# A change to a kernel

A Trainium2 kernel in raw Bass. Each change is traced through the code before it is run; then its result is given, and at the end why.

## The inputs

From the reference program:

~~~python
D_MODEL = 1024
BATCH = 1
SEQ = 512
DEPTH = 1
GRID_W = 64
CTX_LEN = 256
N_HEADS = 16
Q_RANK = 256
KV_RANK = 128
NOPE_DIM = 64
ROPE_DIM = 32
V_DIM = 64
ROPE_THETA = 10000.0
Q_BLOCK = 128
ATTN_SCALE = (NOPE_DIM + ROPE_DIM) ** -0.5
CONV_CH = D_MODEL
CONV_WIDTH = 31
CONV_HALF = CONV_WIDTH // 2
P_HEADS = 8
N_KEYS = 128
N_EXPERTS = N_KEYS * N_KEYS
P_DK = 256
P_TOPK = 16
P_CHUNK = 128
EPS = 1e-6
OFF_Q = 0
OFF_KV = Q_RANK
OFF_CONV = Q_RANK + KV_RANK + ROPE_DIM
OFF_GATE = OFF_CONV + 2 * CONV_CH
N_IN = OFF_GATE + 2 * D_MODEL
DEPTH_2 = 2
N_MIXERS = 2
N_A = (DEPTH_2 + 1) // 2
N_B = DEPTH_2 // 2
A_HEADS = 16
A_QK_DIM = 64
A_V_DIM = 64
A_KV_RANK = 256
IDX_HEADS = 8
IDX_DIM = 64
TOPK_MAX = 256
A_SPLITS = [A_HEADS * A_QK_DIM,
            A_HEADS * A_QK_DIM + A_KV_RANK,
            A_HEADS * A_QK_DIM + A_KV_RANK + IDX_HEADS * IDX_DIM,
            A_HEADS * A_QK_DIM + A_KV_RANK + IDX_HEADS * IDX_DIM + IDX_DIM]
A_IN = A_SPLITS[-1] + IDX_HEADS
def setup_inputs(seed=0):
    out = dict(first_inputs(seed))
    for name, value in second_inputs(seed + 1).items():
        if name != "x":
            out[name + "_2"] = value
    return out
def setup_inputs(seed=0):
    import zlib
    import numpy as np
    out = dict(_drawn_inputs(seed))
    spreads = {}
    factors = {'ctx': 3.555,
     'norm1_g': 5.769,
     'q_norm_g': 8.0,
     'kv_norm_g': 8.0,
     'conv_b': 6.969,
     'conv_ln_g': 5.741,
     'conv_ln_b': 8.0,
     'ada_b_2': 3.517,
     'a_kv_norm_2': 8.0,
     'b_subln_2': 8.0}
    for name, (base, spread) in spreads.items():
        noise = np.random.default_rng([zlib.crc32(name.encode()), seed]).standard_normal(out[name].shape)
        drawn = base * np.exp(spread * noise) if base else spread * noise
        out[name] = __import__('jax').numpy.asarray(drawn.astype(out[name].dtype))
    for name, factor in factors.items():
        out[name] = (out[name] * factor).astype(out[name].dtype)
    return out
~~~

## The kernel

This version passes the check below. Parts that the changes do not touch are left out, as marked.

~~~python
from contextlib import ExitStack
import numpy as np
import concourse.bass as bass
from concourse import mybir
F32 = mybir.dt.float32
F32R = mybir.dt.float32r
U32 = mybir.dt.uint32
ACT = mybir.ActivationFunctionType
ALU = mybir.AluOpType
AX = mybir.AxisListType
P = 128
D = 1024
KC = D // P
T = 512
TC = 256
TB = T // P
KEYS = T + TC
HEADS = 16
PAIRS = HEADS // 2
NOPE, ROPE, VD = 64, 32, 64
QK = NOPE + ROPE
CONV_W = 31
HALF_W = CONV_W // 2
# ... lines 24 to 37 left out
BUCKETS = 32
GRID_W = 64
# ... lines 40 to 45 stand in the diff
R_MLA = R_GATE + 4
R_WO = R_MLA + 2
# ... lines 48 to 51 left out
R_G = R_UP + 5
R_UV = R_G + 9
# ... lines 54 to 61 left out
CHUNK_ROUNDS = NK // RING
EARLY = 20
# ... lines 64 to 70 stand in the diff
                  ("q_norm_g", 2), ("kv_norm_g", 1), ("conv_w", 8 * CONV_W), ("conv_b", 8),
                  ("conv_ln_g", 8), ("conv_ln_b", 8), ("final_g", 8), ("ln_g", 32), ("ln_b", 32),
# ... lines 73 to 76 left out
BIAS_Z = 640
# ... lines 78 to 82 left out
def build(nc, w_all, w_mods, w_modr, c_rows, x_t, ctx_t, pack, trig, trig_q, sub_keys, rel_bias, bias_hot, b_lambda, out):
# ... lines 84 to 86 left out
    bias_row_dram = nc.dram_tensor("bias_row_scratch", [HEADS, P, BIAS_Z], F32)
    bias_rows = bias_row_dram.ap()
    with ExitStack() as ctx:
        def sem(name):
            return ctx.enter_context(nc.semaphore(name))
        base = (nc.sbuf_base + 127) // 128 * 128
        def at(kb, name, shape, dt=F32):
            return nc.alloc_sbuf_tensor_at(name, shape, dt, offset=base + int(kb * 1024))
        raw = [at(4 * j, f"raw{j}", [P, 8, P]) for j in range(RING)]
# ... lines 96 to 102 stand in the diff
        sq = [at(104 + 2 * j, f"sq{j}", [P, T]) for j in range(2)]
        root = at(108, "root", [P, T])
        rinv = at(110, "rinv", [P, T])
        t_sb = [at(112 + 2 * j, f"t_sb{j}", [P, T]) for j in range(2)]
        f_sb = [at(116 + 2 * j, f"f_sb{j}", [P, T]) for j in range(2)]
        pk = at(120, "pk", [P, PACK])
        ident = at(122.5, "ident", [P, P])
        ones = at(123, "ones", [P, P])
        MOD = at(123.5, "MOD", [P, MOD_UP, 2])
        MODX = at(123.625, "MODX", [P, MODX_N])
# ... lines 113 to 119 left out
        cvec = at(124.6875, "cvec", [P, 8, 4])
        shift = at(124.8125, "shift", [P, 8])
        iota = at(125, "iota", [P, P])
        S = 125.5
        ypad = at(S, "ypad", [P, KC, T + 2 * HALF_W])
        KT = [[at(S + kb + 3 * m, f"KT{x}_{m}", [P, KEYS]) for m in range(2)] for x, kb in enumerate((17, 70))]
        CQH = at(S + 23, "CQH", [P, 2, T], F32R)
        CQL = at(S + 27, "CQL", [P, 2, T], F32R)
        CKH = at(S + 31, "CKH", [P, KEYS], F32R)
        CKL = at(S + 34, "CKL", [P, KEYS], F32R)
        trig_sb = at(S + 37, "trig_sb", [P, T])
        CX = at(S + 39, "CX", [P, KC, TC])
        CH = at(S + 47, "CH", [P, KC, TC], F32R)
        CL = at(S + 55, "CL", [P, KC, TC], F32R)
        cqT = at(S + 63, "cqT", [P, 2, T])
        ckvT = at(S + 67, "ckvT", [P, KEYS])
        sig = [at(S + 70 + 2 * j, f"sig{j}", [P, T]) for j in range(2)]
        QT = [[at(kb + 2 * m, f"QT{x}_{m}", [P, T]) for m in range(2)] for x, kb in enumerate((S + 39, 107))]
# ... lines 138 to 143 stand in the diff
        gate_sb = at(S + 33, "gate_sb", [P, KC, T])
        VH = at(S + 49, "VH", [P, KC, T], F32R)
# ... lines 146 to 162 left out
        crow = at(S + 76, "crow", [P, D])
# ... lines 164 to 176 left out
        KVH = at(S, "KVH", [P, 2, T], F32R)
        KVL = at(S + 4, "KVL", [P, 2, T], F32R)
# ... lines 179 to 207 left out
        ps = ctx.enter_context(nc.psum_tensor("ps", [P, 8, T], F32))
        psf = ps[:].rearrange("p b t -> p (b t)")
        def bank(b, n=T):
            return psf[:, b * T:b * T + n]
        def col(name, k=0, n=1):
            c = _cols[name] + k
            return pk[:, c:c + n]
        consts_in = sem("consts_in")
        x_in, ctx_in = sem("x_in"), sem("ctx_in")
        landed = [sem(f"landed{j}") for j in range(RING)]
# ... lines 218 to 224 stand in the diff
        sq_done, sq_used, sums_done, root_done, rinv_done = (
            sem("sq_done"), sem("sq_used"), sem("sums_done"), sem("root_done"), sem("rinv_done"))
        norm_t, norm_f, norm_lo = sem("norm_t"), sem("norm_f"), sem("norm_lo")
        centred = sem("centred")
        x_made = sem("x_made")
        in_evac_a, in_evac_d = sem("in_evac_a"), sem("in_evac_d")
        sig_done, glu_done = sem("sig_done"), sem("glu_done")
        gate_free = sem("gate_free")
        gate_out = [sem(f"gate_out{j}") for j in range(2)]
# ... lines 234 to 270 left out
        def meet(e, who, tally):
            tally["meet"] += 1
            e.drain().then_inc(met[who], 1)
            for n in met:
                if n != who:
                    e.wait_ge(met[n], tally["meet"])
        def split_hi(act, r, j):
            act.wait_ge(landed[j], 16 * r + 16)
            if not (isinstance(r, int) and r == 0):
                act.wait_ge(unit_done, RING * r + j + 1 - RING)
            nc.scalar.activation(w_hi[j][:], raw[j][:], ACT.Copy).then_inc(hi_done, 1)
        def split_lo(dve, r, j):
            dve.wait_ge(hi_done, RING * r + j + 1)
            nc.vector.tensor_tensor(w_lo[j][:], raw[j][:], w_hi[j][:].bitcast(F32),
                                    ALU.subtract).then_inc(lo_done, 1)
        def ahead(r, j):
            return (r, j + AHEAD) if j + AHEAD < RING else (r + 1, j + AHEAD - RING)
        def hi_ahead(act, r, j):
            split_hi(act, *ahead(r, j))
        def lo_ahead(dve, r, j):
            split_lo(dve, *ahead(r, j))
        def product(slot, weight_tiles, out_ap, rhs_pairs, start=True, stop=True):
            last = None
            n = len(weight_tiles)
            for x, (k, (rh, rl)) in enumerate(zip(weight_tiles, rhs_pairs)):
                nc.tensor.matmul(out_ap, w_hi[slot][:, k, :], rh, start=start and x == 0, stop=False)
                nc.tensor.matmul(out_ap, w_hi[slot][:, k, :], rl, start=False, stop=False)
                last = nc.tensor.matmul(out_ap, w_lo[slot][:, k, :], rh, start=False,
                                        stop=stop and x == n - 1)
            return last
        def slab(h, l, lo=0, n=8):
            return [(h[:, k, :], l[:, k, :]) for k in range(lo, lo + n)]
        def pe_unit(pe, r, j, b, pairs, start=True, stop=True):
            pe.wait_ge(lo_done, RING * r + j + 1)
            return product(j, range(8), bank(b), pairs, start, stop)
        def pe_fresh(pe, tl, r, j, b, pairs):
            pe.wait_ge(lo_done, RING * r + j + 1)
            for k in range(8):
                tl["lo"] += 1
# ... lines 310 to 320 stand in the diff
                    ready(k)
                if tl["sq"] >= 2:
                    act.wait_ge(sq_used, tl["sq"] - 1)
                nc.scalar.activation(sq[tl["sq"] % 2][:, 0:w], src(k), ACT.Square).then_inc(sq_done, 1)
                tl["sq"] += 1
# ... lines 326 to 334 stand in the diff
            nc.tensor.matmul(bank(b, w), ones[:], sq[tl["sq"] % 2][:, 0:w], start=(k == 0),
                             stop=(k == n - 1)).then_inc(sq_used, 1)
            tl["sq"] += 1
        def act_root(act, tl, n, w, e, b=4):
            act.wait_ge(sq_used, tl["sq"])
            if tl["root"]:
                act.wait_ge(rinv_done, tl["root"])
# ... lines 342 to 366 stand in the diff
                dve_low(dve, tl, hi, lo, n - 1, w)
        def act_affine(act, tl, n, w, func, a, b, hi=None, dst=None, k0=0):
            for k in range(k0, k0 + n):
                g = tl["f"]
                act.wait_ge(norm_t, tl["t"] + 1)
                if hi is not None:
                    if tl["lo"] >= 2:
                        act.wait_ge(norm_lo, tl["lo"] - 1)
# ... lines 375 to 386 left out
        def pe_mean(pe, tl, src, k, made=False, b=5):
# ... lines 388 to 390 left out
            mm = nc.tensor.matmul(bank(b), ones[:], src(k), start=(k == 0), stop=(k == KC - 1))
# ... lines 392 to 394 left out
        def dve_centre(dve, tl, src, b=5):
# ... lines 396 to 399 left out
            for k in range(KC):
                nc.vector.tensor_tensor(src(k), src(k), rinv[:], ALU.subtract).then_inc(centred, 1)
# ... lines 402 to 410 left out
        def pe_dense8(pe, r0, evac, pairs, tl=None):
            for n in range(8):
                if n >= 4:
                    pe.wait_ge(evac, n - 3)
                pe_unit(pe, r0 + n // 4, n % 4, n % 4, pairs).then_inc(unit_done, 1)
# ... lines 416 to 421 left out
        def _(sp):
            def weights(r, j):
                sp.wait_ge(lo_done, RING * r + j + 1 - RING)
# ... lines 425 to 460 stand in the diff
                for u, x in ((7, 2), (8, None), (9, 3), (10, None), (11, 4), (12, 5), (13, 6), (14, 7), (15, 8),
# ... lines 462 to 468 stand in the diff
                    weights(r, j)
            for u in range(3 * RING + 1):
                weights(R_DSA_IN + u // RING, u % RING)
# ... lines 472 to 478 left out
            for k in range(KC):
                sp.wait_ge(norm_f, NORM_TILES - KC + k + 1)
                sp.dma_start(out[:, k, :], X[:, k, :]).then_inc(out_done, 16)
            sp.wait_ge(out_done, 16 * KC)
        @block.gpsimd
        def _(pool):
# ... lines 485 to 523 left out
            for a in range(2):
                if a:
                    pool.wait_ge(unit_done, RING * R_DIFF)
                for p in range(PAIRS):
                    for m in range(2):
                        if p >= 2:
                            pool.wait_ge(att[a]["mx"], 8 * (p - 1))
                        src = bass.AP(bias_row_dram, (2 * p + m) * P * BIAS_Z + P - 1,
# ... lines 532 to 689 left out
        def act_mlp(act, tl, a, r0):
            sc, L = nc.scalar, mlp[a]
            for i in range(2):
                for n in range(16):
# ... lines 694 to 697 left out
                    sc.activation(t_sb[n % 2][:], bank(j), ACT.Relu).then_inc(L["free"], 1)
                    act.wait_ge(L["sq"], 16 * i + n + 1)
                    sc.activation(HH[:, n, :], f_sb[n % 2][:], ACT.Copy).then_inc(L["hh"], 1)
                for n in range(16):
                    hi_ahead(act, r0 + i * 8 + 4 + n // 4, n % 4)
        @block.scalar
# ... lines 704 to 762 stand in the diff
                if k == 0:
                    sc.activation(KT[x][0][0:NOPE, 0:T], psf[0:NOPE, b * T:b * T + T], ACT.Copy)
                    ins = sc.activation(KT[x][1][0:NOPE, 0:T], psf[NOPE:P, b * T:b * T + T], ACT.Copy)
# ... lines 766 to 786 left out
            def turned(t, x):
# ... lines 788 to 791 left out
                sc.activation(PT[:, 3 * x:3 * x + 3, b * P:(b + 1) * P],
                              bank(4 + x, 3 * P).rearrange("p (c k) -> p c k", c=3), ACT.Copy).then_inc(tp_evac, 1)
            def heads_out(p):
# ... lines 795 to 801 stand in the diff
                p, n = t // 8, t % 8
# ... lines 803 to 1011 left out
        def dve_mod(dve, slot, times, at_col):
            dve.wait_ge(mod_landed[slot], 16 * times)
            nc.vector.scalar_tensor_tensor(mod_in[slot][:], mod_in[slot][:], 1.0, crow[:], ALU.mult, ALU.mult,
                                           accum_out=at_col).then_inc(modx_used, 1)
# ... lines 1016 to 1252 left out
        def dve_mlp(dve, tl, a, r0):
# ... lines 1254 to 1257 left out
            for i in range(2):
# ... lines 1259 to 1268 left out
                for n in range(16):
                    lo_ahead(dve, r0 + i * 8 + 4 + n // 4, n % 4)
                    if n % 2:
# ... lines 1272 to 1275 left out
                        else:
                            v.tensor_tensor(Y2[:, d, :], Y2[:, d, :], bank(4 + d % 4), ALU.add).then_inc(L["acc"], 1)
                            dve.drain()
                            v.scalar_tensor_tensor(X[:, d, :], Y2[:, d, :], gain[:, d, 1:2], X[:, d, :],
                                                   ALU.mult, ALU.add).then_inc(x_made, 1)
            dve.drain()
        @block.vector
# ... lines 1283 to 1290 stand in the diff
            dve.drain()
# ... lines 1292 to 1320 stand in the diff
                    y = ypad[:, c, t:t + T]
                    acc = f_sb[t % 2]
                    if t == 0:
                        dve.wait_ge(tap_done, 32 * c)
                        ins = v.tensor_scalar(acc[:], y, w, pk[:, bass.ds(c + _cols["conv_b"], 1)],
                                              ALU.mult, ALU.add)
                    elif t == 1:
                        ins = v.tensor_scalar(acc[:], y, w, None, ALU.mult)
                    else:
                        dve.wait_ge(tap_done, 32 * c + t - 1)
                        ins = v.scalar_tensor_tensor(acc[:], y, w, acc[:], ALU.mult, ALU.add)
                    ins.then_inc(tap_done, 1)
# ... lines 1333 to 1369 stand in the diff
                v.scalar_tensor_tensor(t_sb[1][0:NOPE], ps[NOPE:P, b, :], SCALE1, trig2[NOPE:P], ALU.mult, ALU.mult)
                dve.drain()
                for m in range(2):
                    rows = slice(ROPE * m, ROPE * m + ROPE)
                    ins = v.tensor_tensor(QT[p % 2][m][NOPE:QK], t_sb[0][rows], t_sb[1][rows], ALU.add)
                ins.then_inc(gen_out, 1)
# ... lines 1376 to 1384 left out
                                ALU.mult).then_inc(p_done, 1)
# ... lines 1386 to 1399 stand in the diff
            for t in range(BLOCKS):
                p, n = t // 8, t % 8
                more = p + 1 < PAIRS
# ... lines 1403 to 1432 stand in the diff
            meet(dve, "dve", tl)
            yk = lambda k: ypad[:, k, 0:T]
# ... lines 1435 to 1454 left out
            for n in range(8):
# ... lines 1456 to 1463 left out
                v.tensor_tensor(Mg[:, n, :], Mg[:, n, :], f_sb[0][:], ALU.add).then_inc(pw_evac, 1)
                if n:
                    merged_low(n - 1)
            merged_low(7)
# ... lines 1468 to 1476 stand in the diff
            meet(dve, "dve", tl)
# ... lines 1478 to 1517 left out
            def summed(q, x, r=None):
# ... lines 1519 to 1522 left out
                    dve.wait_ge(acc_mm, 14 * q + (x - x // 8 + 1))
# ... lines 1524 to 1531 stand in the diff
            def in_lo(r, c):
                lo_ahead(dve, r, c)
                n = MODX_N - 8 + RING * (r - R_DSA_IN) + c
                dve_mod(dve, n % 2, n // 2 + 1, MODX[:, n:n + 1])
            dve.wait_ge(crow_done, 2)
# ... lines 1537 to 1898 left out
        def pe_mlp(pe, tl, a, r0):
            L, main = mlp[a], slab(RH, RL)
            for i in range(2):
                for n in range(16):
                    if 16 * i + n >= RING:
                        pe.wait_ge(L["free"], 16 * i + n + 1 - RING)
                    if i == 0 and n == 0:
                        pe_fresh(pe, tl, r0, 0, 0, main).then_inc(unit_done, 1)
                    else:
                        pe_unit(pe, r0 + i * 8 + n // 4, n % 4, n % 4, main).then_inc(unit_done, 1)
# ... lines 1909 to 1919 left out
        def _(pe):
# ... lines 1921 to 1956 stand in the diff
                if p:
                    pe.wait_ge(gen_out, 8 * p + k)
                if k == 0:
                    pe.wait_ge(lo_done, RING * R_MLA + p + 1)
# ... lines 1961 to 1977 left out
            def scores(t):
# ... lines 1979 to 1986 left out
                mm(bank(o + 1, TC), q, KT[p % 2][m][0:QK, T:KEYS], start=True, stop=True).then_inc(s_done, 1)
# ... lines 1988 to 1995 left out
            def values(h, x):
# ... lines 1997 to 2002 left out
                for c in range(3 * x, 3 * x + 3):
                    ins = mm(ps[VD * m:VD * m + VD, 6, :], Vk[p % 2][:, c, VD * m:VD * m + VD],
# ... lines 2005 to 2011 stand in the diff
                p, n = t // 8, t % 8
# ... lines 2013 to 2023 left out
                if n == 0 and p:
                    piece(p, 7, 7)
                if n and p + 1 < PAIRS:
                    piece(p + 1, n - 1, 7)
# ... lines 2028 to 2034 stand in the diff
                    pe.wait_ge(wo_evac, n - 3)
                pe_unit(pe, R_WO + n // 4, n % 4, n % 4, main).then_inc(unit_done, 1)
# ... lines 2037 to 2039 left out
            for n in range(8):
# ... lines 2041 to 2044 left out
                if n == 0:
                    pe_fresh(pe, tl, R_PW, 0, 0, slab(VH, VL)).then_inc(unit_done, 1)
                else:
                    pe_unit(pe, R_PW + n // 4, n % 4, n % 4, slab(VH, VL)).then_inc(unit_done, 1)
# ... lines 2049 to 2054 left out
            for n in range(1, 8):
# ... lines 2056 to 2059 left out
                pe_unit(pe, R_OUT + n // 4, n % 4, n % 4, main).then_inc(unit_done, 1)
# ... lines 2061 to 2218 left out
def kernel(**inputs):
# ... lines 2220 to 2222 left out
    def tiles(w):
        n = w.shape[1] // P
        return w.reshape(8, P, n, P).transpose(2, 1, 0, 3)
# ... lines 2226 to 2274 left out
    stream.append(np.stack([tiles(wb[:, D * x:D * (x + 1)]) for x in (1, 2, 0)], 1).reshape(24, P, 8, P))
    stream.append(tiles(a["b_w_o_2"][0]))
    stream += mlp_units(1)
# ... lines 2278 to 2284 stand in the diff
        return np.ascontiguousarray(v.reshape(-1, P).T)
    cs = [a["c"].reshape(8, P), a["c_ctx"].reshape(8, P), a["c_2"].reshape(8, P), a["c_2"].reshape(8, P)]
# ... lines 2287 to 2292 left out
    arrays = {
# ... lines 2294 to 2297 left out
        "pack": pack, "trig": rope_tables(), "trig_q": rope_tables()[np.repeat([2, 2, 3, 3], 32) * 32 + np.tile(np.arange(32), 4)],
# ... lines 2299 to 2310 left out
~~~

## The check

Each version is built for the chip and then run in the instruction-level simulator with its race detector on. The run must end, and the outputs must be finite and agree with the reference within bounds. A version can fail by a data race, a semaphore race, a deadlock, NaN or inf, wrong values, a read of memory that it has not written, or a refusal by the build. The simulator fills memory that was never written with NaN and refuses most reads of bytes that still belong to an earlier tile. The race detector takes semaphore waits and drains, with what follows from them, as order. Queue order serves between TensorE's matmuls and transposes, except in the row-tile case below; on another engine it does not order a compute instruction's write after an earlier compute instruction's read, whatever the distance. It also counts as data races, when nothing orders them, two engines on one PSUM bank and 32-partition quadrant, reads included; two matmuls from different row tiles of one tiling mode into one bank and quadrant; and two Pool instructions in which different Q7 cores both read or both write the same 16 partitions, the cores being counted from each operand's start partition. A wait on an engine's compute instruction covers its earlier compute instructions. Most reads of SBUF or PSUM bytes last written under another tensor's name are refused, padding included.

## Change 1, to the kernel above

~~~diff
--- before.py
+++ after.py
@@ -40,6 +40,7 @@
 RING = 4
 AHEAD = 3
 BLOCKS = 8 * PAIRS
+EARLY_CONV = 5 * (CONV_W + 1)
 R_IN = 0
 R_CONV = 1
 R_GATE = R_CONV + 4
@@ -64,7 +65,8 @@
 LATE = CHUNK_ROUNDS - EARLY
 MOD_UP = 16
 MODX_N = 32 + 96
-MLA_MODS = 32
+MLA_MODS = 24
+FIRST_MODS = 32
 _cols = {}
 _at = 0
 for _name, _n in [("c", 8 * 4), ("b_mod", 48), ("ada_b", 96), ("norm1_g", 8), ("norm2_g", 8),
@@ -96,7 +98,7 @@
         w_hi = [at(16 + 4 * j, f"w_hi{j}", [P, 8, P], F32R) for j in range(RING)]
         w_lo = [at(32 + 4 * j, f"w_lo{j}", [P, 8, P], F32R) for j in range(RING)]
         mod_in = [at(48 + 4 * j, f"mod_in{j}", [P, D]) for j in range(2)]
-        mod_up = [at(kb, f"mod_up{j}", [P, 8, 8, P]) for j, kb in enumerate((16, 72))]
+        mod_up = [at(kb, f"mod_up{q}", [P, 2, MOD_UP * P]) for q, kb in enumerate((72, 88, 125.5 + 17, 125.5 + 63))]
         X = at(56, "X", [P, KC, T])
         RH = at(72, "RH", [P, KC, T], F32R)
         RL = at(88, "RL", [P, KC, T], F32R)
@@ -138,6 +140,8 @@
         VT = at(S + 43, "VT", [P, KEYS])
         Vk = [at(kb, f"Vk{x}", [P, 6, P]) for x, kb in enumerate((S + 46, 104))]
         trig2 = at(S + 80, "trig2", [P, T])
+        mrow = at(S + 47, "mrow", [P, MOD_UP * P])
+        rinvc = at(S + 79, "rinvc", [P, TC])
         Pm = [at(S + kb, f"Pm{j}", [P, KEYS]) for j, kb in enumerate((49, 52, 67))]
         PT = at(S + 55, "PT", [P, 6, T])
         Mg = at(S + 17, "Mg", [P, KC, T])
@@ -218,7 +222,9 @@
         hi_done, lo_done, unit_done = sem("hi_done"), sem("lo_done"), sem("unit_done")
         mod_landed = [sem(f"mod_landed{j}") for j in range(2)]
         up_in = [sem(f"up_in{q}") for q in range(4)]
+        mod_rows, mod_copied, mod_ready = sem("mod_rows"), sem("mod_copied"), sem("mod_ready")
         mod_used, modx_used = sem("mod_used"), sem("modx_used")
+        trig_in, ckv_made = sem("trig_in"), sem("ckv_made")
         crow_in, crow_done = sem("crow_in"), sem("crow_done")
         consts_made, cvec_done = sem("consts_made"), sem("cvec_done")
         met = {n: sem(f"met_{n}") for n in ("pe", "act", "dve")}
@@ -310,11 +316,6 @@
                 pe.wait_ge(norm_lo, tl["lo"])
                 ins = product(j, (k,), bank(b), pairs[k:k + 1], start=(k == 0), stop=(k == 7))
             return ins
-        def pe_mod(pe, out_ap, tile):
-            for k in range(8):
-                mm = nc.tensor.matmul(out_ap, tile[:, k, :], cvec[:, k, 0:2],
-                                      start=(k == 0), stop=(k == 7))
-            mm.then_inc(mod_used, 1)
         def act_squares(act, tl, src, n, w, ready=None):
             for k in range(n):
                 if ready is not None:
@@ -326,9 +327,9 @@
         def pe_sums(pe, tl, n, w, b=4):
             for k in range(n):
                 pe_sum(pe, tl, k, n, w, b)
-        def pe_sum(pe, tl, k, n, w, b=4):
+        def pe_sum(pe, tl, k, n, w, b=4, other=False):
             if k == 0:
-                if tl["root"]:
+                if tl["root"] and not other:
                     pe.wait_ge(root_done, tl["root"])
                 tl["root"] += 1
             pe.wait_ge(sq_done, tl["sq"] + 1)
@@ -342,25 +343,25 @@
             nc.scalar.activation(root[:, 0:w], bank(b, w), ACT.Sqrt, bias=eps[:, e:e + 1],
                                  scale=1.0 / (n * P)).then_inc(root_done, 1)
             tl["root"] += 1
-        def dve_rinv(dve, tl, w):
+        def dve_rinv(dve, tl, w, inv=rinv):
             tl["root"] += 1
             dve.wait_ge(root_done, tl["root"])
-            nc.vector.reciprocal(rinv[:, 0:w], root[:, 0:w]).then_inc(rinv_done, 1)
+            nc.vector.reciprocal(inv[:, 0:w], root[:, 0:w]).then_inc(rinv_done, 1)
             dve.drain()
-        def dve_scale(dve, tl, src, k, w):
+        def dve_scale(dve, tl, src, k, w, inv=rinv):
             g = tl["t"]
             if g >= 2:
                 dve.wait_ge(norm_f, g - 1)
-            nc.vector.tensor_tensor(t_sb[g % 2][:, 0:w], src(k), rinv[:, 0:w], ALU.mult).then_inc(norm_t, 1)
+            nc.vector.tensor_tensor(t_sb[g % 2][:, 0:w], src(k), inv[:, 0:w], ALU.mult).then_inc(norm_t, 1)
             tl["t"] += 1
         def dve_low(dve, tl, hi, lo, k, w):
             dve.wait_ge(norm_f, tl["f"] + 1)
             nc.vector.tensor_tensor(lo(k), f_sb[tl["f"] % 2][:, 0:w], hi(k).bitcast(F32),
                                     ALU.subtract).then_inc(norm_lo, 1)
             tl["f"] += 1
-        def dve_scaled(dve, tl, src, n, w, hi=None, lo=None):
+        def dve_scaled(dve, tl, src, n, w, hi=None, lo=None, inv=rinv):
             for k in range(n):
-                dve_scale(dve, tl, src, k, w)
+                dve_scale(dve, tl, src, k, w, inv)
                 if hi is not None and k:
                     dve_low(dve, tl, hi, lo, k - 1, w)
             if hi is not None:
@@ -425,36 +426,44 @@
                 sp.dma_start(raw[j][:].rearrange("p a b -> p (a b)"),
                              w_all[r * RING + j]).then_inc(landed[j], 16)
             sp.dma_start(pk[:], pack).then_inc(consts_in, 16)
-            sp.dma_start(trig_sb[:], trig).then_inc(consts_in, 16)
-            sp.dma_start(trig2[:], trig_q).then_inc(consts_in, 16)
             for q in range(4):
-                sp.dma_start(mod_up[q // 2][:, 4 * (q % 2):4 * (q % 2) + 4].rearrange("p m a b -> p m (a b)"),
-                             w_mods[4 * q:4 * q + 4].rearrange("m p x -> p m x")).then_inc(up_in[q], 16)
+                sp.dma_start(mod_up[q][:].rearrange("p a x -> p (a x)"), w_mods[q]).then_inc(up_in[q], 16)
                 if q == 0:
                     sp.dma_start(X[:], x_t).then_inc(x_in, 16)
-            sp.dma_start(CX[:], ctx_t).then_inc(ctx_in, 16)
+                if q == 1:
+                    sp.dma_start(CX[:], ctx_t).then_inc(ctx_in, 16)
             for j in range(RING):
                 sp.dma_start(raw[j][:].rearrange("p a b -> p (a b)"), w_all[j]).then_inc(landed[j], 16)
-            sp.dma_start(crow[:], bass.AP(c_rows.tensor, 0, [[0, P], [1, D]])).then_inc(crow_in, 16)
+            sp.dma_start(trig_sb[:], trig).then_inc(trig_in, 16)
+            sp.dma_start(trig2[:], trig_q).then_inc(trig_in, 16)
             def modulation(n, slot):
                 sp.wait_ge(modx_used, n - 1)
                 sp.dma_start(mod_in[slot][:], w_modr[n]).then_inc(mod_landed[slot], 16)
             for x in range(2):
                 sp.dma_start(mod_in[x][:], w_modr[x]).then_inc(mod_landed[x], 16)
-            with sp.Fori(1, R_MLA + 1) as r:
+            for j in range(RING):
+                weights(1, j)
+            sp.wait_ge(norm_lo, 2 * KC)
+            sp.dma_start(crow[:], bass.AP(c_rows.tensor, 0, [[0, P], [1, D]])).then_inc(crow_in, 16)
+            with sp.Fori(2, R_MLA + 1) as r:
                 for j in range(RING):
                     weights(r, j)
-            for u in range(RING, 4 * RING):
+            for u in range(RING, 10 * RING):
                 weights(R_MLA + u // RING, u % RING)
-                for n in range(max(4 * (u - 6), 2), min(4 * (u - 5), MLA_MODS)):
+                for n in range(max(3 * (u - 6), 2), min(3 * (u - 5), MLA_MODS)):
                     modulation(n, n % 2)
-            with sp.Fori(R_MLA + 4, R_UV) as r:
+                if u == 4 * RING - 1:
+                    for x in range(2):
+                        modulation(MLA_MODS + x, x)
+                if 31 <= u < 37:
+                    modulation(MLA_MODS + u - 29, (u - 29) % 2)
+            with sp.Fori(R_MLA + 10, R_UV) as r:
                 for j in range(RING):
                     weights(r, j)
             for j in range(RING):
                 weights(R_UV, j)
             for x in range(2):
-                modulation(MLA_MODS + x, x)
+                modulation(FIRST_MODS + x, x)
             for u in range(7):
                 weights(R_UV + 1 + u // RING, u % RING)
             with sp.Fori(0, LATE - 1) as m:
@@ -462,7 +471,7 @@
                              (16, None), (17, 9), (18, None)):
                     weights(m * 3 + (R_UV + 1 + u // RING), u % RING)
                     if x is not None:
-                        modulation(m * 8 + (MLA_MODS + x), x % 2)
+                        modulation(m * 8 + (FIRST_MODS + x), x % 2)
             weights(R_UV + 3 * LATE - 1, 3)
             with sp.Fori(R_UV + 3 * LATE, R_DSA_IN) as r:
                 for j in range(RING):
@@ -704,59 +713,72 @@
         def _(act):
             tl = Tally()
             sc = nc.scalar
-            act.wait_ge(consts_in, 48)
+            act.wait_ge(consts_in, 16)
             sc.activation(cvec[:].rearrange("p a b -> p (a b)"), col("c", 0, 32), ACT.Silu).then_inc(cvec_done, 1)
             act.wait_ge(consts_made, 1)
             act.wait_ge(x_in, 16)
             act_squares(act, tl, xk, KC, T)
+            act.wait_ge(ctx_in, 16)
+            act_squares(act, tl, lambda k: CX[:, k, :], KC, TC)
             act_root(act, tl, KC, T, 0)
-            meet(act, "act", tl)
+            act_root(act, tl, KC, TC, 0, 5)
+            for j in range(AHEAD):
+                split_hi(act, 0, j)
+            act.wait_ge(mod_rows, 1)
+            for n in range(2):
+                sc.activation(mrow[0:2, n * T:(n + 1) * T], ps[0:2, n, :], ACT.Copy).then_inc(mod_copied, 1)
+            act.wait_ge(mod_ready, 1)
             act_affine(act, tl, KC, T, ACT.Identity, lambda k: gain[:, k, 0:1],
                        lambda k: MOD[:, k, 0:1], hi=rhk)
-            act.wait_ge(ctx_in, 16)
-            act_squares(act, tl, lambda k: CX[:, k, :], KC, TC)
-            act_root(act, tl, KC, TC, 0)
+            hi_ahead(act, R_IN, 0)
             act_affine(act, tl, KC, TC, ACT.Identity, lambda k: gain[:, k, 1:2],
                        lambda k: MOD[:, k, 1:2], hi=lambda k: CH[:, k, :])
-            for j in range(AHEAD):
-                split_hi(act, 0, j)
-            meet(act, "act", tl)
-            for j in range(RING):
-                hi_ahead(act, R_IN, j)
-                if j < 2:
-                    act.wait_ge(unit_done, j + 1)
-                    sc.activation(cqT[:, j, :], bank(j), ACT.Copy).then_inc(in_evac_a, 1)
-            with act.Fori(0, 4) as i:
+            for j in range(2):
+                act.wait_ge(unit_done, j + 1)
+                sc.activation(cqT[:, j, :], bank(j), ACT.Copy).then_inc(in_evac_a, 1)
+                hi_ahead(act, R_IN, 1 + j)
+            act_squares(act, tl, lambda k: cqT[:, k, :], 2, T)
+            hi_ahead(act, R_IN, 3)
+            for n, (lo, w) in enumerate(((0, T), (T, TC))):
+                act.wait_ge(ckv_made, n + 1)
+                act_squares(act, tl, lambda k: ckvT[:, lo:lo + w], 1, w)
+            def keys_affine(lo, w):
+                act_affine(act, tl, 1, w, ACT.Identity, lambda k: col("kv_norm_g"), lambda k: 0.0,
+                           hi=lambda k: CKH[:, lo:lo + w])
+            def glu_gate(i, j):
+                act.wait_ge(unit_done, RING * (R_CONV + i) + j + 1)
+                if not isinstance(i, int):
+                    act.wait_ge(glu_done, 2 * i)
+                sc.activation(sig[j // 2][:], bank(j), ACT.Sigmoid).then_inc(sig_done, 1)
+            hi_ahead(act, R_CONV, 0)
+            act_root(act, tl, 2, T, 0)
+            hi_ahead(act, R_CONV, 1)
+            act_affine(act, tl, 2, T, ACT.Identity, lambda k: col("q_norm_g", k),
+                       lambda k: 0.0, hi=lambda k: CQH[:, k, :])
+            act_root(act, tl, 1, T, 0, 7)
+            glu_gate(0, 1)
+            hi_ahead(act, R_CONV, 2)
+            keys_affine(0, T)
+            act_root(act, tl, 1, TC, 0, 5)
+            hi_ahead(act, R_CONV, 3)
+            glu_gate(0, 3)
+            keys_affine(T, TC)
+            with act.Fori(1, 4) as i:
                 for j in range(RING):
                     hi_ahead(act, R_CONV + i, j)
                     if j % 2:
-                        act.wait_ge(unit_done, RING * (R_CONV + i) + j + 1)
-                        act.wait_ge(glu_done, 2 * i)
-                        sc.activation(sig[j // 2][:], bank(j), ACT.Sigmoid).then_inc(sig_done, 1)
+                        glu_gate(i, j)
             act.wait_ge(glu_done, 8)
-            act.drain().then_inc(gate_free, RING)
             with act.Fori(0, 4) as i:
                 for j in range(RING):
                     hi_ahead(act, R_GATE + i, j)
                     act.wait_ge(unit_done, RING * (R_GATE + i) + j + 1)
                     act.wait_ge(gate_out[j % 2], 32 * i + 16 * (j // 2))
                     sc.activation(sig[j % 2][:], bank(j), ACT.Sigmoid).then_inc(gate_free, 1)
-                    act.wait_ge(gate_free, RING * i + j + 1 + RING)
+                    act.wait_ge(gate_free, RING * i + j + 1)
                     act.dma_start(gates_dram[i * 4 + j], sig[j % 2][:]).then_inc(gate_out[j % 2], 16)
-            act_squares(act, tl, lambda k: cqT[:, k, :], 2, T)
-            act_root(act, tl, 2, T, 0)
-            act_affine(act, tl, 2, T, ACT.Identity, lambda k: col("q_norm_g", k),
-                       lambda k: 0.0, hi=lambda k: CQH[:, k, :])
-            for lo, w in ((0, T), (T, TC)):
-                act_squares(act, tl, lambda k: ckvT[:, lo:lo + w], 1, w)
-                act_root(act, tl, 1, w, 0)
-                act_affine(act, tl, 1, w, ACT.Identity, lambda k: col("kv_norm_g"), lambda k: 0.0,
-                           hi=lambda k: CKH[:, lo:lo + w])
-            for j in range(2):
-                act.wait_ge(gate_out[j], 16 * 8)
             act.wait_ge(crow_in, 16)
             sc.activation(crow[:], crow[:], ACT.Silu).then_inc(crow_done, 1)
-            meet(act, "act", tl)
             def piece_out(p, k, b):
                 act.wait_ge(gen_mm, 8 * p + k + 1)
                 x = p % 2
@@ -795,7 +817,10 @@
                 act.wait_ge(pv_done, 4 * p + 4)
                 sc.activation(RH[:, p, :], bank(6), ACT.Copy).then_inc(o_hi, 1)
             for k in (0, 1, 3, 4, 5, 6, 7):
-                piece_out(0, k, k)
+                if k == 6:
+                    for x in range(2):
+                        act.wait_ge(gate_out[x], 16 * 8)
+                piece_out(0, k, (k + 4) % 8)
             exponential(0)
             exponential(1)
             for t in range(BLOCKS):
@@ -1283,8 +1308,18 @@
         def _(dve):
             tl = Tally()
             v = nc.vector
+            dve.wait_ge(consts_in, 16)
+            dve.wait_ge(consts_made, 1)
             dve.wait_ge(x_in, 16)
-            dve.wait_ge(mod_used, MOD_UP)
+            dve.wait_ge(ctx_in, 16)
+            dve_rinv(dve, tl, T)
+            dve_rinv(dve, tl, TC, rinvc)
+            for j in range(AHEAD):
+                split_lo(dve, 0, j)
+            dve.wait_ge(mod_rows, 1)
+            for n in range(2, 4):
+                v.tensor_copy(mrow[0:2, n * T:(n + 1) * T], ps[0:2, n, :]).then_inc(mod_copied, 1)
+            dve.wait_ge(mod_used, 1)
             for c in range(2):
                 v.tensor_tensor(MOD[:, 0:MOD_UP, c], bank(7, 2 * MOD_UP).rearrange("p (m c) -> p m c", c=2)[:, :, c],
                                 col("b_mod", 0, MOD_UP), ALU.add)
@@ -1292,29 +1327,25 @@
             for c in range(2):
                 v.scalar_tensor_tensor(gain[:, :, c], MOD[:, 8:16, c], 1.0, col("norm1_g", 0, 8),
                                        ALU.add, ALU.mult)
-            dve_rinv(dve, tl, T)
-            meet(dve, "dve", tl)
+            dve.drain().then_inc(mod_ready, 1)
             dve_scaled(dve, tl, xk, KC, T, rhk, rlk)
-            dve_rinv(dve, tl, TC)
-            dve_scaled(dve, tl, lambda k: CX[:, k, :], KC, TC, lambda k: CH[:, k, :], lambda k: CL[:, k, :])
-            for j in range(AHEAD):
-                split_lo(dve, 0, j)
-            meet(dve, "dve", tl)
-            for j in range(RING):
+            lo_ahead(dve, R_IN, 0)
+            dve_scaled(dve, tl, lambda k: CX[:, k, :], KC, TC, lambda k: CH[:, k, :], lambda k: CL[:, k, :], rinvc)
+            for j in range(1, 3):
                 lo_ahead(dve, R_IN, j)
-                if j == 2:
-                    dve.wait_ge(unit_done, 3)
-                    v.tensor_copy(ckvT[:, 0:T], bank(2))
-                    v.tensor_copy(ckvT[:, T:KEYS], bank(5, TC))
-                if j == 3:
-                    dve.wait_ge(unit_done, 4)
-                    v.tensor_tensor(t_sb[0][NOPE:QK], ps[NOPE:QK, 3, :], trig_sb[NOPE:QK], ALU.mult)
-                    v.tensor_tensor(t_sb[1][NOPE:QK], ps[QK:P, 3, :], trig_sb[QK:P], ALU.mult)
-                    dve.drain()
-                    for m in range(2):
-                        v.tensor_tensor(KT[0][m][NOPE:QK, 0:T], t_sb[0][NOPE:QK], t_sb[1][NOPE:QK], ALU.add)
-                        v.tensor_copy(KT[0][m][NOPE:QK, T:KEYS], ps[NOPE:QK, 6, 0:TC])
-                    dve.drain().then_inc(in_evac_d, 1)
+            dve.wait_ge(unit_done, 3)
+            v.tensor_copy(ckvT[:, 0:T], bank(2)).then_inc(ckv_made, 1)
+            v.tensor_copy(ckvT[:, T:KEYS], bank(5, TC)).then_inc(ckv_made, 1)
+            lo_ahead(dve, R_IN, 3)
+            dve.wait_ge(unit_done, 4)
+            dve.wait_ge(trig_in, 32)
+            v.tensor_tensor(t_sb[0][NOPE:QK], ps[NOPE:QK, 3, :], trig_sb[NOPE:QK], ALU.mult)
+            v.tensor_tensor(t_sb[1][NOPE:QK], ps[QK:P, 3, :], trig_sb[QK:P], ALU.mult)
+            dve.drain()
+            for m in range(2):
+                v.tensor_tensor(KT[0][m][NOPE:QK, 0:T], t_sb[0][NOPE:QK], t_sb[1][NOPE:QK], ALU.add)
+                v.tensor_copy(KT[0][m][NOPE:QK, T:KEYS], ps[NOPE:QK, 6, 0:TC])
+            dve.drain().then_inc(in_evac_d, 1)
             def taps(c, lo, hi):
                 for t in range(lo, min(hi, CONV_W)):
                     w = pk[:, bass.ds(c * CONV_W + (_cols["conv_w"] + t), 1)]
@@ -1333,37 +1364,43 @@
             def store_conv(c):
                 dve.wait_ge(tap_done, 32 * c + CONV_W)
                 v.tensor_tensor(ypad[:, c, 0:T], f_sb[0][:], f_sb[1][:], ALU.add).then_inc(tap_done, 1)
-            def conv_round(i):
-                for j in range(RING):
-                    lo_ahead(dve, R_CONV + i, j)
-                    if j % 2:
-                        dve.wait_ge(sig_done, 2 * i + j // 2 + 1)
-                        v.tensor_tensor(ypad[:, i * 2 + j // 2, HALF_W:HALF_W + T], bank(j - 1),
-                                        sig[j // 2][:], ALU.mult).then_inc(glu_done, 1)
-                    if not isinstance(i, int):
-                        if j == 0:
-                            dve.wait_ge(glu_done, i)
-                        taps(i - 1, 8 * j, 8 * j + 8)
-                if not isinstance(i, int):
-                    store_conv(i - 1)
-            conv_round(0)
-            with dve.Fori(1, 4) as i:
-                conv_round(i)
-            dve.wait_ge(glu_done, KC)
-            with dve.Fori(0, 3) as i:
-                for j in range(RING):
-                    lo_ahead(dve, R_GATE + i, j)
-                    taps(i + 3, 8 * j, 8 * j + 8)
-                store_conv(i + 3)
-            for j in range(RING):
-                lo_ahead(dve, R_GATE + 3, j)
-            dve_rinv(dve, tl, T)
-            dve_scaled(dve, tl, lambda k: cqT[:, k, :], 2, T, lambda k: CQH[:, k, :], lambda k: CQL[:, k, :])
-            for lo, w in ((0, T), (T, TC)):
-                dve_rinv(dve, tl, w)
+            def conv_steps(lo, hi):
+                for g in range(lo, hi):
+                    c, t = g // (CONV_W + 1), g % (CONV_W + 1)
+                    if t == 0:
+                        dve.wait_ge(glu_done, c + 1)
+                    if t < CONV_W:
+                        taps(c, t, t + 1)
+                    else:
+                        store_conv(c)
+            def glu(i, j):
+                dve.wait_ge(sig_done, 2 * i + j // 2 + 1)
+                v.tensor_tensor(ypad[:, i * 2 + j // 2, HALF_W:HALF_W + T], bank(j - 1),
+                                sig[j // 2][:], ALU.mult).then_inc(glu_done, 1)
+            def keys_scaled(lo, w):
                 dve_scaled(dve, tl, lambda k: ckvT[:, lo:lo + w], 1, w, lambda k: CKH[:, lo:lo + w],
                            lambda k: CKL[:, lo:lo + w])
-            meet(dve, "dve", tl)
+            lo_ahead(dve, R_CONV, 0)
+            dve_rinv(dve, tl, T)
+            lo_ahead(dve, R_CONV, 1)
+            dve_scaled(dve, tl, lambda k: cqT[:, k, :], 2, T, lambda k: CQH[:, k, :], lambda k: CQL[:, k, :])
+            dve_rinv(dve, tl, T)
+            glu(0, 1)
+            lo_ahead(dve, R_CONV, 2)
+            keys_scaled(0, T)
+            dve_rinv(dve, tl, TC)
+            lo_ahead(dve, R_CONV, 3)
+            glu(0, 3)
+            keys_scaled(T, TC)
+            for u in range(28):
+                i, j = u // RING, u % RING
+                lo_ahead(dve, R_CONV + 1 + i, j)
+                conv_steps(EARLY_CONV * u // 28, EARLY_CONV * (u + 1) // 28)
+                if i < 3 and j % 2:
+                    glu(1 + i, j)
+            for x in range(2):
+                dve.wait_ge(gate_out[x], 16 * 8)
+            dve.wait_ge(crow_done, 1)
             def rotated(p, b):
                 dve.wait_ge(gen_mm, 8 * p + 3)
                 v.scalar_tensor_tensor(t_sb[0][0:NOPE], ps[0:NOPE, b, :], SCALE1, trig2[0:NOPE], ALU.mult, ALU.mult)
@@ -1386,14 +1423,13 @@
             def low_part(p):
                 dve.wait_ge(o_hi, p + 1)
                 v.tensor_tensor(RL[:, p, :], bank(6), RH[:, p, :].bitcast(F32), ALU.subtract).then_inc(o_lo, 1)
-            def conv_taps(p, lo, hi):
-                taps(6 + p // 4, 8 * (p % 4) + lo, 8 * (p % 4) + hi)
-            def mod_sum(p, y):
-                n = 4 * p + y
+            def mla_conv(p, lo, hi):
+                conv_steps(EARLY_CONV + 12 * p + lo, EARLY_CONV + 12 * p + hi)
+            def mod_sum(n):
                 dve_mod(dve, n % 2, n // 2 + 1, MODX[:, n:n + 1])
             for m in range(2):
                 v.tensor_copy(KT[1][m][NOPE:QK], KT[0][m][NOPE:QK])
-            rotated(0, 2)
+            rotated(0, 6)
             largest(0)
             largest(1)
             normalised(0)
@@ -1403,30 +1439,28 @@
                 if t + 1 < BLOCKS:
                     normalised(t + 1)
                 if n == 0:
-                    mod_sum(p, 0)
-                    conv_taps(p, 0, 2)
+                    mod_sum(3 * p)
+                    mla_conv(p, 0, 2)
                 elif n == 1 and p:
                     low_part(p - 1)
                 elif n == 2:
                     lo_ahead(dve, R_MLA + p // RING, p % RING)
                 elif n == 3:
-                    mod_sum(p, 1)
+                    mla_conv(p, 4, 5)
                 elif n == 4:
                     if more:
                         rotated(p + 1, 7)
                 elif n == 5:
-                    mod_sum(p, 3)
+                    mod_sum(3 * p + 2)
                 elif n >= 6:
-                    conv_taps(p, n, n + 1)
+                    mla_conv(p, 2 * n - 4, 2 * n - 2)
                 if t + 2 < BLOCKS:
                     largest(t + 2)
                 if n == 0:
-                    conv_taps(p, 2, 4)
+                    mla_conv(p, 2, 4)
                 elif n == 4:
-                    conv_taps(p, 4, 6)
-                    mod_sum(p, 2)
-                if n == 7 and p % 4 == 3:
-                    store_conv(6 + p // 4)
+                    mla_conv(p, 5, 8)
+                    mod_sum(3 * p + 1)
             low_part(PAIRS - 1)
             dve.drain()
             v.tensor_tensor(MODX[:, 0:MLA_MODS], MODX[:, 0:MLA_MODS], col("b_mod", MOD_UP, MLA_MODS), ALU.add)
@@ -1468,9 +1502,12 @@
             v.scalar_tensor_tensor(gain[:, :, 0], MODX[:, 16:24], 1.0, col("norm2_g", 0, 8), ALU.add, ALU.mult)
             for n in range(8):
                 lo_ahead(dve, R_OUT + n // 4, n % 4)
+                mod_sum(MLA_MODS + n)
                 dve.wait_ge(unit_done, RING * R_OUT + n + 1)
                 v.scalar_tensor_tensor(X[:, n, :], bank(n % 4), MODX[:, n:n + 1], X[:, n, :],
                                        ALU.mult, ALU.add).then_inc(out_evac, 1)
+            v.tensor_tensor(MODX[:, MLA_MODS:FIRST_MODS], MODX[:, MLA_MODS:FIRST_MODS],
+                            col("b_mod", MOD_UP + MLA_MODS, 8), ALU.add)
             dve_rinv(dve, tl, T)
             dve_scaled(dve, tl, xk, KC, T, rhk, rlk)
             dve_retrieve(dve, tl)
@@ -1524,8 +1561,8 @@
                 dve.wait_ge(acc_done, 16 * q + (x // 8) * (d + 1))
                 v.tensor_tensor(Y[:, d, :], Y[:, d, :], bank(4 + d % 4), ALU.add).then_inc(acc_done, 1)
             def mod_turn(m, x):
-                dve_mod(dve, x % 2, m * 4 + (MLA_MODS // 2 + x // 2 + 1),
-                        MODX[:, bass.ds(m * 8 + (MLA_MODS + x), 1)])
+                dve_mod(dve, x % 2, m * 4 + (FIRST_MODS // 2 + x // 2 + 1),
+                        MODX[:, bass.ds(m * 8 + (FIRST_MODS + x), 1)])
             def up_lo(r, c, m):
                 lo_ahead(dve, r, c)
                 mod_turn(m, 2 + c)
@@ -1921,36 +1958,53 @@
             tl = Tally()
             mm = nc.tensor.matmul
             pe.wait_ge(cvec_done, 1)
-            for m in range(MOD_UP):
-                if m % 4 == 0:
-                    pe.wait_ge(up_in[m // 4], 16)
-                pe_mod(pe, bank(7)[:, 2 * m:2 * m + 2], mod_up[m // 8][:, m % 8])
-                if m == 7:
+            for k in range(KC):
+                if k % 2 == 0:
+                    pe.wait_ge(up_in[k // 2], 16)
+                for n in range(4):
+                    ins = mm(ps[0:2, n, :], cvec[:, k, 0:2], mod_up[k // 2][:, k % 2, n * T:(n + 1) * T],
+                             start=(k == 0), stop=(k == KC - 1))
+                if k == 3:
                     pe.wait_ge(consts_made, 1)
                     pe_sums(pe, tl, KC, T)
-            meet(pe, "pe", tl)
-            pe_sums(pe, tl, KC, TC)
-            meet(pe, "pe", tl)
+                if k == 5:
+                    for x in range(KC):
+                        pe_sum(pe, tl, x, KC, TC, 5, True)
+            ins.then_inc(mod_rows, 1)
+            pe.wait_ge(mod_copied, 4)
+            for m in range(MOD_UP):
+                ins = nc.tensor.transpose(bank(7)[:, 2 * m:2 * m + 2], mrow[0:2, m * P:(m + 1) * P], ident[0:2, 0:2])
+            ins.then_inc(mod_used, 1)
             main = slab(RH, RL)
+            pe_fresh(pe, tl, R_IN, 0, 0, main).then_inc(unit_done, 1)
+            pe_unit(pe, R_IN, 1, 1, main).then_inc(unit_done, 1)
+            for j in range(2, RING):
+                pe_unit(pe, R_IN, j, j, main)
+            pe.wait_ge(norm_lo, 2 * KC)
+            for j in range(2, RING):
+                product(j, range(8), bank(3 + j, TC), slab(CH, CL)).then_inc(unit_done, 1)
+            pe_sums(pe, tl, 2, T)
+            pe_sum(pe, tl, 0, 1, T, 7, True)
+            pe.wait_ge(in_evac_a, 2)
             for j in range(RING):
-                u = pe_unit(pe, R_IN, j, j, main)
-                if j >= 2:
-                    u = product(j, range(8), bank(3 + j, TC), slab(CH, CL))
-                u.then_inc(unit_done, 1)
-            pe.wait_ge(in_evac_a, 2)
-            pe.wait_ge(in_evac_d, 1)
-            with pe.Fori(0, 4) as i:
+                if j == 2:
+                    pe.wait_ge(in_evac_d, 1)
+                    pe_sum(pe, tl, 0, 1, TC, 5, True)
+                pe_unit(pe, R_CONV, j, j, main).then_inc(unit_done, 1)
+            with pe.Fori(1, 4) as i:
                 for j in range(RING):
-                    pe.wait_ge(glu_done, 2 * i)
+                    pe.wait_ge(glu_done, 2 * i + (j // 2 - 1))
                     pe_unit(pe, R_CONV + i, j, j, main).then_inc(unit_done, 1)
-            with pe.Fori(0, 4) as i:
+            for j in range(RING):
+                pe.wait_ge(glu_done, 7 + j // 2)
+                pe_unit(pe, R_GATE, j, j, main).then_inc(unit_done, 1)
+            with pe.Fori(1, 4) as i:
                 for j in range(RING):
-                    pe.wait_ge(gate_free, RING * i + j + 1)
+                    pe.wait_ge(gate_free, RING * i + (j + 1 - RING))
                     pe_unit(pe, R_GATE + i, j, j, main).then_inc(unit_done, 1)
-            pe_sums(pe, tl, 2, T)
-            pe_sums(pe, tl, 1, T)
-            pe_sums(pe, tl, 1, TC)
-            meet(pe, "pe", tl)
+            pe.wait_ge(root_done, tl["root"])
+            tl["lo"] += KC + 4
+            pe.wait_ge(norm_lo, tl["lo"])
             cq = slab(CQH, CQL, 0, 2)
             def piece(p, k, b):
                 pp = p % RING
@@ -2005,7 +2059,9 @@
                              PT[:, c, :], start=(c == 0), stop=(c == 5))
                 ins.then_inc(pv_done, 1)
             for k in range(8):
-                piece(0, k, k)
+                if k == 4:
+                    pe.wait_ge(gate_free, RING * 4)
+                piece(0, k, (k + 4) % 8)
             scores(0)
             scores(1)
             for t in range(BLOCKS):
@@ -2028,7 +2084,6 @@
             values(HEADS - 1, 0)
             values(HEADS - 1, 1)
             meet(pe, "pe", tl)
-            tl["lo"] += KC + KC + 4
             pe_means(pe, tl, lambda k: ypad[:, k, 0:T])
             for n in range(8):
                 if n >= 4:
@@ -2278,7 +2333,7 @@
     stream.append(zeros(RING, P, 8, P))
     w_all = np.concatenate(stream, 0).reshape(-1, P, 8 * P)
     assert w_all.shape[0] == RING * (ROUNDS + 1), w_all.shape
-    w_mods = tiles(a["w_mod"][0][:, 0:MOD_UP * P]).reshape(MOD_UP, P, 8 * P)
+    w_mods = a["w_mod"][0][:, 0:MOD_UP * P].reshape(4, 2, P, MOD_UP * P).transpose(0, 2, 1, 3).reshape(4, P, 2 * MOD_UP * P)
     rest = np.concatenate([a["w_mod"][0][:, MOD_UP * P:], a["ada_w_2"][0], a["ada_w_2"][1]], 1)
     w_modr = rest.T.reshape(MODX_N, P, D)
     def cols(v):
~~~

### Trace

1. The diff in order.
- Constants: `EARLY_CONV` = 160, `MLA_MODS` 32→24, `FIRST_MODS` = 32.
- `mod_up` becomes four [P,2,2048] tiles (16 KiB) at 72, 88, S+17, S+63.
- New `mrow` at S+47 (8 KiB) and `rinvc` at S+79 (1 KiB).
- New semaphores `mod_rows`, `mod_copied`, `mod_ready`, `trig_in`, `ckv_made`. `pe_mod` goes; `pe_sum` gains `other`, `dve_rinv` and `dve_scale` gain `inv`.
- SP: loads reordered, `crow` later, modulation schedule 3 per unit.
- ACT, DVE, PE preambles lose the early `meet` calls; rounds R_IN and R_CONV are interleaved with norms.
- First pieces use bank (k+4)%8.
- Conv steps spread over rounds and attention; 8 modulations move to the R_OUT loop.
- Host: `w_mods` relaid.

2. Space of `mod_up`. Tiles at 72..88 and 88..104 are RH and RL; S+17..33 covers KT0 (S+17..23), CQH, CQL and CKH up to S+33; S+63..79 covers cqT (S+63..67), ckvT (S+67..70), sig (S+70..74), and crow (S+76..80). `mrow` S+47..55 is CH (S+47..55). `rinvc` S+79..80 is the tail of crow (S+76..80). CX S+39..47, trig_sb S+37..39, trig2 S+80. Each overlay needs its last reader ordered before the new writer.

3. RH over `mod_up[0]` and RL over `mod_up[1]`. ACT writes RH in `act_affine` after `act.wait_ge(mod_ready, 1)`. `mod_ready` follows DVE's `wait_ge(mod_used, 1)`, which PE increments on the last transpose, after all matmuls. PE completes in program order, so every `mod_up` read precedes. RL is written by DVE after the same. Closed by `mod_used`.

4. `mrow` under CH. Written by ACT and DVE (rows 0:2), read by PE transposes, ended by `mod_used`; CH is written after `mod_ready`. Transposes wait `mod_copied` ≥ 4: two from ACT, two from DVE. Operands: in [2,128] fp32, identity [2,2], output [128,2] in bank 7 at column 2m. Are identities ready? `consts_made` was waited at k == 3. Bank 7 columns 0..31 fp32, each transpose overwrites only its own columns; it accumulates nothing. Bank 0–3 row tiles: the matmul has K=128 with M=2; the transpose has K=2. Different row tiles of one tiling mode into one bank and quadrant would matter; here banks 0–3 and bank 7 differ. Sums use banks 4 and 5, all K=128.

5. DVE's copies of banks 2 and 3 and ACT's of 0 and 1 follow `mod_rows` = 1, on the last matmul. Interleaved accumulation groups sit in separate banks 0..3, 4, 5, so `first_mm` clears do not cross. `pe_fresh` for (R_IN,0) then writes bank 0 after `mod_copied` ≥ 4. Bank 7 is read by DVE before `mod_ready`; the next writer is `pe_sum(..., 7, True)`, later than `norm_lo` waits on DVE. Ordered.

6. Squares and roots. ACT's squares: 8 main (w 512), 8 context. PE: sums for X set `tl["root"]` 0→1; context with `other=True` skips the root wait, bank 5, root 1→2. ACT: `act_root(...T,0)` waits `sq_used` ≥ 16, root into bank 4, `root_done` 1; the second root waits `rinv_done` ≥ 1 because `root` is shared. DVE: `dve_rinv` first waits `root_done` 1, second 2 into `rinvc`. Could PE stall at sq? ACT squares need PE's `sq_used`; PE reaches k == 3 after `up_in[1]`, and context sums at k == 5 after `up_in[2]`. No ACT wait blocks those. Closed.

7. Does the context DMA order hold? CX is loaded to S+39..47 with no overlap to `mod_up` (S+17..33, S+63..79). `crow` S+76..80 overlaps `mod_up[3]` and `rinvc`. SP waits `norm_lo` ≥ 16 before it. `norm_lo` 16 means all 8 context lows are done, and each follows the scale reading `rinvc`. Closed. But SP first does `weights(1, j)`: `lo_done` ≥ 4*1+j+1-4 = 1..4. `lo_done` 4 comes from `lo_ahead(R_IN,0)` = (0,3), printed between the X and context scalings. No cycle.

8. `trig_sb` S+37 and `trig2` S+80: outside the new tiles. Waited at `trig_in` 32 before first read; `rotated` on DVE is later. `consts_in` now reaches 16 only; any other readers of `consts_in` (Pool) would be in left-out lines. A Pool wait for 48 would hang, but those lines are unchanged and unprinted; PE and ACT printed use 16. The old ACT line was the one that waited 48, and DVE reached `pk` through it, so other waiters are not indicated.

9. ypad at S..S+17: 8·542·4 = 17344 bytes = 16.94 KiB, below S+17. Halo memset is in unprinted lines. KT0 writes at S+17: by then `mod_up[2]` is dead.

10. Split counts. ACT `split_hi(0, 0..2)`, DVE `split_lo` same; then `hi_ahead(R_IN,0)`→(0,3), `hi_ahead(R_IN,1)`→(1,0) needs `unit_done` ≥ 1 (ACT waited j=0 first), `(R_IN,2)`→(1,1) needs 2, `(R_IN,3)`→(1,2) needs 3. `hi_ahead(R_CONV,0)`→(1,3) needs 4. PE's units 3 and 4 follow `norm_lo` ≥ 16, which needs ACT's context affine, placed earlier. DVE: `lo_ahead(R_IN,1)`→(1,0), (R_IN,2)→(1,1), then `unit_done` 3. Good. w_hi reuse: old unit in slot read by product; slot 2's unit 3 increment comes only from the context product, so both readers are covered. Slot 0's unit increments alone. But w_lo[j] writes by DVE follow `hi_done`, itself after `unit_done`. Closed.

11. `ckvT` (S+67) and `cqT` (S+63) under `mod_up[3]`: dead by then. DVE copies `bank(2)` and `bank(5,TC)` after `unit_done` 3; context outputs are bank 5 (j=2) and bank 6 (j=3). Bank 5 before: context sums, read by `act_root(..., 5)`; PE's product into 5 follows `norm_lo` 16. Closed.

12. q and kv sums. PE after unit 4: `pe_sums(2,T)` bank 4 waits `root_done` ≥ 2 (satisfied). root→3. ACT squares cqT: reading ACT's own writes `cqT` after `in_evac_a`; a same-engine read-after-write. The order for cqT: copy j=0, `hi_ahead`, copy j=1, `hi_ahead`, squares of k=0. In the squares `tl["sq"]`=16, wait `sq_used` ≥ 15, which carries nothing about the copies. Does anything ACT waits on cover cqT's last write? `hi_ahead(R_IN,2)` waits `landed[1]` and `unit_done` ≥ 2; neither depends on `in_evac_a`. The Trainium skill's VectorE page measures a stale same-engine read-after-write, including a ScalarE accumulator output used as the next `scale`. The check, however, says queue order fails for "a write after an earlier read"; the read-after-write case needs comparison with code that passes: `hi` at `act_affine`, DVE `rotated` drains between t_sb and its reader, and old `dve_scaled` after `dve_rinv` also drains. In the old code cqT's ACT copy and its squares were separated by many rounds of waits.

13. What is the check's rule for read-after-write on one engine? "queue order ... on another engine it does not order a write after an earlier read, whatever the distance". That names WAR; RAW may be served by depth. In passing code `taps` wait `tap_done` t−1 for the write two steps earlier, so a RAW at distance two is explicitly waited there. For cqT k=0 the intervening ACT instructions are a split, copy 1 and a split; for k=1 they are a split and square 0. `ahead(R_IN,2)` places a w_hi activation in between. Passing attention code around `tap_done` also waits, which indicates that RAW on one engine needs a wait or an explicit drain. Yet `act_squares`' second call waits `sq_used` ≥ 16 before square k=1 (`tl["sq"]`=17): PE increments that from earlier squares, which are older than the copies.

14. DVE has the same shape: `v.tensor_copy(ckvT...)` then `keys_scaled(0, T)` reads ckvT; in between `dve_rinv` waits `root_done`, which follows ACT squares gated by `ckv_made`, and drains. Ordered. On DVE `MOD`/`gain` to ACT: `dve.drain().then_inc(mod_ready)`. Careful there; by contrast the cqT reads in ACT have neither drain nor wait on `in_evac_a`. DVE's read of cqT in `dve_scaled` follows `root_done` 3, issued after ACT's copies: "A wait on an engine's compute instruction covers its earlier compute instructions." PE's `in_evac_a` wait comes after the sums.

15. `sig` at S+70 and `conv` counts: 28 turns cover 160 steps, five channels; glu(0,·) gives channels 0,1; turn u=4i+3 gives more; channel c needs at step 32c: c=2 at u≈11, supplied by u=1. Tail: 160+12·8 = 256 = 8·32. `mod_sum` 0..23 then 24..31 match MLA_MODS. SP's modulations 26..31 at u 31..36 wait `modx_used` n−1. In R_OUT, `dve_mod` reads `crow` (S+76), as before.

16. `mod_sum(MLA_MODS+n)` writes MODX 24..31, and the bias add comes after the loop without a drain: it reads MODX column 31 just written by `accum_out`, with one `scalar_tensor_tensor` between. In the earlier place a `dve.drain()` stands right before the 24-column add. Here none is printed, and the `dve.wait_ge(unit_done...)` is a PE count that does not cover column 31. A second same-engine read-after-write, and a write over it too.

17. Weighing. The schedule and counts close by semaphores. Two same-engine dependences carry no wait or drain: cqT copy to square on ACT, and MODX accumulators to the bias add on DVE. Whether the detector takes queue order for a read after a write is the open point; the check withdraws it explicitly only for a write after a read, and the bias add rewrites bytes that only an earlier write touched. Elsewhere the kernel drains or waits at such places with care: `dve.drain()` before the first bias add and `tap_done` at distance two. The forecast is a data race, with a pass as the alternative if queue order serves such pairs.

Verdict before the run: it fails with a data race (chance of passing: 45 in 100).

### Result

The version failed with a data race.

~~~text
RaceCondition: Single-core race (core 0)
READ(cqT_105) without proper synchronization with prior op WRITE(cqT_105) which is Activation instruction #58, but this READ is only synchronized with Activation instructions through #53.
Prior Instruction I-1214 : ACT Activation wait:S[unit_done]>=1 out=[dt.float32@cqT_105_set:[[1024, 128], [1, 512]]] in=[dt.float32@ps_set:[[4096, 128], [1, 512]], 0, 1, 0] func=ActivationFunctionType.Copy  update:S[in_evac_a]++1
Current Instruction I-1224 : ACT Activation wait:S[sq_used]>=15 out=[dt.float32@sq0_70_set:[[512, 128], [1, 512]]] in=[dt.float32@cqT_105_set:[[1024, 128], [1, 512]], 0, 1, 0] func=ActivationFunctionType.Square  update:S[sq_done]++1
~~~

## Why change 1 failed

Another version passed the same check. Against the failing version (the hunks that bear on the fault; 6 others are left out):

~~~diff
--- before.py
+++ after.py
@@ -737,6 +731,7 @@
                 act.wait_ge(unit_done, j + 1)
                 sc.activation(cqT[:, j, :], bank(j), ACT.Copy).then_inc(in_evac_a, 1)
                 hi_ahead(act, R_IN, 1 + j)
+            act.wait_ge(in_evac_a, 2)
             act_squares(act, tl, lambda k: cqT[:, k, :], 2, T)
             hi_ahead(act, R_IN, 3)
             for n, (lo, w) in enumerate(((0, T), (T, TC))):
@@ -1392,6 +1387,7 @@
             lo_ahead(dve, R_CONV, 3)
             glu(0, 3)
             keys_scaled(T, TC)
+            dve.drain()
             for u in range(28):
                 i, j = u // RING, u % RING
                 lo_ahead(dve, R_CONV + 1 + i, j)
@@ -1502,12 +1499,9 @@
             v.scalar_tensor_tensor(gain[:, :, 0], MODX[:, 16:24], 1.0, col("norm2_g", 0, 8), ALU.add, ALU.mult)
             for n in range(8):
                 lo_ahead(dve, R_OUT + n // 4, n % 4)
-                mod_sum(MLA_MODS + n)
                 dve.wait_ge(unit_done, RING * R_OUT + n + 1)
                 v.scalar_tensor_tensor(X[:, n, :], bank(n % 4), MODX[:, n:n + 1], X[:, n, :],
                                        ALU.mult, ALU.add).then_inc(out_evac, 1)
-            v.tensor_tensor(MODX[:, MLA_MODS:FIRST_MODS], MODX[:, MLA_MODS:FIRST_MODS],
-                            col("b_mod", MOD_UP + MLA_MODS, 8), ALU.add)
             dve_rinv(dve, tl, T)
             dve_scaled(dve, tl, xk, KC, T, rhk, rlk)
             dve_retrieve(dve, tl)
~~~

The pair is named: I-1214, ACT's `sc.activation(cqT[:, j, :], bank(j), ACT.Copy)` for j = 0 (it waits `unit_done` ≥ 1), and I-1224, the square that reads cqT into `sq0`. With `tl["sq"]` = 16 that is k = 0, slot 16 % 2 = 0, with the wait `sq_used` ≥ 15. Between them stand only `hi_ahead`, copy 1 and `hi_ahead`.

Those waits count loads, PE units and squares older than the copies. None reaches ACT instruction #58; the message puts ACT's knowledge at #53. The deciding rule comes from the message: a read after a write on one engine's queue, TensorE's matmuls and transposes aside, needs a wait or drain covering the write.

Before the change, `act.drain().then_inc(gate_free, RING)` and later `gate_free` waits stood between copies and squares; moving the squares up lost them.

The repair's `act.wait_ge(in_evac_a, 2)` counts both copies, so it is a real cure.

Chip: unclear. The Trainium skill's VectorE page measured stale same-engine reads, a ScalarE accumulator used as the next `scale` included, but reports that one intervening DVE op removes the effect. Here three ACT instructions intervene; ACT at that distance is not stated.

The trace in hindsight. The forecast was right, and step 12 found the reported pair by the right cause; steps 13 and 17 left the rule open, and the message settles that ACT queue order does not serve this read after write.

Step 13's "second call" is wrong: it is the second trip of one call. Step 17's "Two same-engine dependences carry no wait or drain" undercounts: the last `dve_low` reads index 19, `f_sb[1]`, and tap 1 rewrites `f_sb[1]` with no covering wait. The passing version adds `dve.drain()` there; that race is likely, not run.

Step 16's MODX bias add is absent from the passing version; whether it raced was not run. Step 8's Pool waits rested on left-out lines, and its "PE and ACT printed use 16" is wrong: ACT and DVE wait `consts_in` ≥ 16, while PE waits `cvec_done` and `consts_made`. Step 6's "root into bank 4" is wrong too: `act_root` reads bank 4 and writes `root`. Step 15's "as before" is unsupported: before the change no `dve_mod` stood in the R_OUT loop, and whether another tile overwrites `crow` by then rests on left-out lines.

To carry over. When a change moves an engine's read close behind its own write, check that some wait or drain after the write covers it, and list what ordering the removed distance used to supply.
